# A change to a kernel

A Trainium2 kernel in Tile for eight cores. Each change is traced through the code before it is run; then its result is given, and at the end why.

## The inputs

From the reference program:

~~~python
D_MODEL = 2048
BATCH = 1
SEQ = 256
DEPTH = 1
A_HEADS = 8
A_HEAD_DIM = 128
A_WIDTH = A_HEADS * A_HEAD_DIM
MOBA_BLOCK = 256
MOBA_TOPK = 3
MOBA_Q_CHUNK = 16
ROPE_THETA = 500000.0
ROPE_DIM = A_HEAD_DIM // 4
R_HEADS = 8
R_KEY_DIM = 128
R_VAL_DIM = 128
R_KWIDTH = R_HEADS * R_KEY_DIM
R_VWIDTH = R_HEADS * R_VAL_DIM
R_CHUNK = 64
N_BRANCH = 2
D_FF = 4 * D_MODEL
D_IN = 3 * A_WIDTH + 2 * R_KWIDTH + 2 * R_VWIDTH + N_BRANCH * D_MODEL
EPS = 1e-6
kernel_name = "hybrid_moba_hgrn2_gated_merge_block"
_drawn_inputs = setup_float32
def setup_float32(seed: int = 0) -> dict:
    key = jax.random.key(0)
    ks = jax.random.split(key, 16)
    f32 = jnp.float32
    def nrm(k, shape, fan_in):
        return jax.random.normal(k, shape, f32) * (fan_in ** -0.5)
    def gain(k, shape):
        return 1.0 + 0.02 * jax.random.normal(k, shape, f32)
    return {
        "x": jax.random.normal(ks[0], (BATCH, SEQ, D_MODEL), f32),
        "w_in": nrm(ks[1], (DEPTH, D_MODEL, D_IN), D_MODEL),
        "b_gate": 0.02 * jax.random.normal(ks[2], (DEPTH, N_BRANCH, D_MODEL), f32),
        "attn_norm_g": gain(ks[3], (DEPTH, D_MODEL)),
        "q_norm_g": gain(ks[4], (DEPTH, A_HEAD_DIM)),
        "k_norm_g": gain(ks[5], (DEPTH, A_HEAD_DIM)),
        "hgrn_lb_logits": 0.5 * jax.random.normal(ks[6], (DEPTH + 1, R_KWIDTH), f32),
        "hgrn_out_norm_g": gain(ks[7], (DEPTH, R_VAL_DIM)),
        "w_up_a": nrm(ks[8], (DEPTH, A_WIDTH, D_MODEL), A_WIDTH),
        "w_up_r": nrm(ks[9], (DEPTH, R_VWIDTH, D_MODEL), R_VWIDTH),
        "w_out": nrm(ks[10], (DEPTH, D_MODEL, D_MODEL), D_MODEL),
        "mlp_norm_g": gain(ks[11], (DEPTH, D_MODEL)),
        "w_mlp1": nrm(ks[12], (DEPTH, D_MODEL, D_FF), D_MODEL),
        "w_mlp2": nrm(ks[13], (DEPTH, D_FF, D_MODEL), D_FF),
    }
def setup_float32(seed=0):
    import zlib
    import numpy as np
    out = dict(_drawn_inputs(seed))
    spreads = {}
    factors = {'b_gate': 8.0,
     'attn_norm_g': 7.369,
     'q_norm_g': 8.0,
     'k_norm_g': 8.0,
     'hgrn_lb_logits': 2.976,
     'hgrn_out_norm_g': 31.956,
     'mlp_norm_g': 9.127}
    for name, (base, spread) in spreads.items():
        noise = np.random.default_rng([zlib.crc32(name.encode()), seed]).standard_normal(out[name].shape)
        drawn = base * np.exp(spread * noise) if base else spread * noise
        out[name] = jnp.asarray(drawn.astype(out[name].dtype))
    for name, factor in factors.items():
        out[name] = (out[name] * factor).astype(out[name].dtype)
    return out
def setup_inputs():
    return {k: jnp.asarray(v).astype(jnp.bfloat16) for k, v in setup_float32(0).items()}
~~~

## The kernel

This version passes the check below. Parts that the changes do not touch are left out, as marked.

~~~python
import numpy as np
import concourse.bass as bass
from concourse import mybir
from concourse.libnrt import PhysicalAddress, logical_to_physical_core_id
from concourse.replica_groups import get_dma_mask_from_physical
BF = mybir.dt.bfloat16
F32 = mybir.dt.float32
U8 = mybir.dt.uint8
ACT = mybir.ActivationFunctionType
ALU = mybir.AluOpType
AX = mybir.AxisListType
EPS = 1e-6
CORES = ("core_a", "core_b", "hbm")
def input_shard_spec():
    return {
        "w_up_a": (None, None, CORES),
        "w_up_r": (None, None, CORES),
        "w_out": (None, None, CORES),
        "w_mlp1": (None, None, CORES),
        "b_gate": (None, None, CORES),
# ... lines 21 to 26 stand in the diff
    ang = pos[:, None] * inv[None, :]
    cos = np.cos(ang).astype(np.float32).reshape(2, 128, 16)
    sin = np.sin(ang).astype(np.float32).reshape(2, 128, 16)
    rope = np.concatenate([cos, cos, -sin, sin], axis=2).transpose(1, 0, 2)
# ... lines 31 to 38 left out
def _after(tc, later, first):
    tc.add_manual_dep(
        later.ins, first.ins.name,
        mybir.DependencyInfo(mybir.DependencyClass.Sync, mybir.DependencyReason.DATA),
        reason="a load issued behind an exchange",
    )
def kernel(tc, ins, outs):
    nc = tc.nc
    out = outs[0]
    V, S, G, T = nc.vector, nc.scalar, nc.gpsimd, nc.tensor
# ... lines 49 to 51 left out
    steps = []
    def at(place):
        def add(fn):
# ... lines 55 to 65 stand in the diff
         tc.sbuf_pool(name="cst", bufs=1) as cst, \
         tc.sbuf_pool(name="wts", bufs=1) as wts, \
         tc.sbuf_pool(name="act", bufs=1) as act, \
# ... lines 69 to 71 left out
        def sb(name, shape, dt=BF, pool=None, **kw):
            return (pool or act).tile(shape, dt, name=name, **kw)
        def mm_bank(name, shape):
            return pmm.tile(shape, F32, name=name, tag="mm")
        def sm_bank(name, shape, dt=F32):
            return psm.tile(shape, dt, name=name, tag="sm")
        e1 = [sb(f"e1_{b}", [128, 256]) for b in range(2)]
        r1 = [sb(f"r1_{b}", [128, 8, 256]) for b in range(2)]
        e2 = [sb(f"e2_{h}", [128, 2, 128]) for h in range(2)]
        r2 = [sb(f"r2_{h}", [128, 8, 2, 128]) for h in range(2)]
        e3 = [sb(f"e3_{h}", [128, 2, 128]) for h in range(2)]
# ... lines 83 to 96 stand in the diff
                for arm in tc.SwitchCoreId([mybir.EngineType.Pool], n=128):
                    even = arm.logical - arm.logical % 2
                    n = 0
                    for head in range(2):
# ... lines 101 to 103 left out
                        cc.remote_dma(dst[:, arm.logical % 2], src[:, head], remote_sem=sem_of[id(dst)],
                                      pid=to.pnc, routing_id=to.rid, dma_engine_mask=mask)
                cc.wait_inc(sem_of[id(dst)], n, acquire=[dst[:]])
            def gather(dst, src, pat="R p a t -> S p R a t"):
                n = cc.remote_dma_broadcast_einops(dst[:], src[:], remote_sem=sem_of[id(dst)], repeat=pat)
                cc.wait_inc(sem_of[id(dst)], n, acquire=[dst[:]])
# ... lines 110 to 113 left out
            nc.scalar.dma_start(out=vec[0:16, :], in_=ins["attn_norm_g"][0, :].rearrange("(k p) -> k p", p=128))
# ... lines 115 to 118 left out
            pid = nc.sync.partition_id()
            ident = sb("ident", [128, 128], pool=cst)
# ... lines 121 to 142 left out
            G.affine_select(out=causal[:], in_=causal[:], compare_op=ALU.is_ge, fill=-1e30, base=0, pattern=[[-1, 128]], channel_multiplier=1)
            def rsqrt(dst, src, mult, n):
                G.tensor_scalar(dst, src, mult, EPS, ALU.mult, ALU.add)
                G.tensor_tensor(dst, dst, mhalf[:, 0:n], ALU.pow)
            win = ins["w_in"]
            par = pid % 2
            def load_in(dst, col, width, a=0, n=16):
                return nc.sync.dma_start(out=dst[:, a:a + n, :], in_=win[0, a * 128:(a + n) * 128, bass.ds(pid * width + col, width)].rearrange("(k p) c -> p k c", p=128))
            def load_pair(dst, even_col, odd_col, a):
                c = pid * 128 + even_col + par * (odd_col - 128 - even_col)
                return nc.sync.dma_start(out=dst[:, a * 8:a * 8 + 8, :], in_=win[0, a * 1024:(a + 1) * 1024, bass.ds(c, 256)].rearrange("(k p) c -> p k c", p=128))
            def load_k(dst, src, a, n=8):
                return nc.sync.dma_start(out=dst[:, a * n:a * n + n, :], in_=src[a * n * 128:(a + 1) * n * 128, :].rearrange("(k p) c -> p k c", p=128))
            wA = sb("wA", [128, 16, 256], pool=wts, tag="w8_0")
            wB = sb("wB", [128, 16, 256], pool=wts, tag="w8_1")
            wC = sb("wC", [128, 16, 256], pool=wts, tag="wig")
            wG = sb("wG", [128, 16, 128], pool=wts)
            wg = [sb(f"wg{b}", [128, 16, 256], pool=wts, tag=f"w8_{2 + b}") for b in range(2)]
            for a in range(2):
# ... lines 162 to 175 stand in the diff
                    T.matmul(pwm[:], warm[:, 0:128], warm[:], start=True, stop=True)
            at(9.1)(_)
            banks = {}
            col = sb("col", [128, 32], F32, pool=cst)
            @at(12.3)
            def _():
                pv = sm_bank("pv", [128, 16], BF)
                T.transpose(pv[:], vec[0:16, :], ident[0:16, 0:16])
                V.tensor_copy(col[:, 0:16], pv[:])
            hT = sb("hT", [128, 16, 256])
            ss = sb("ss", [128, 2, 2], F32)
            rs = sb("rs", [128, 2], F32)
# ... lines 188 to 191 left out
            def turn(c, h):
# ... lines 193 to 195 left out
                pu = pmm.tile([128, 8 - m, 128], BF, name="pt2", tag="mm")
# ... lines 197 to 205 left out
            def _():
                for h in range(2):
                    S.activation(junk[h], x[h][:, 0:1024], ACT.Square, accum_out=ss[:, h, 0:1])
            dg = sb("dg", [128, 2, 128], F32, tag="tgt10")
            @at(16.5)
            def _():
                S.activation(junk[2], x[0][:, 1024:2048], ACT.Square, accum_out=ss[:, 0, 1:2])
                V.scalar_tensor_tensor(junk[3], x[1][:, 1024:2048], 1.0, x[1][:, 1024:2048], ALU.mult, ALU.mult, accum_out=ss[:, 1, 1:2])
                G.tensor_tensor(rs[:], ss[:, :, 0], ss[:, :, 1], ALU.add)
                rsqrt(rs[:], rs[:], 1.0 / 2048, 2)
            @at(19.0)
            def _():
                for h in range(2):
                    V.tensor_scalar(dg[:, h, :], identf[:], rs[:, h:h + 1], None, ALU.mult)
                G.tensor_scalar(rsh[:], rs[:], 0.5, 0.0, ALU.mult, ALU.add)
# ... lines 221 to 227 stand in the diff
                    T.matmul(prb[:, h, :], ones_f[:], dg[:, h, :], start=True, stop=True)
                S.copy(RB[:], prb[:].rearrange("p h t -> p (h t)"))
# ... lines 230 to 244 stand in the diff
                S.activation(lb[:, 3:4], lb[:, 3:4], ACT.Tanh, scale=0.5)
                V.tensor_scalar(hb[:], col[:, 16:20], 0.5, None, ALU.mult)
# ... lines 247 to 258 stand in the diff
                V.tensor_copy(mg[:], pv3[:])
            def proj_calls(w, c0, ps, t0=0, n=256, ks=range(16)):
                return [((lambda k=k: (ps(), w[:, k, c0:c0 + 128], hT[:, k, t0:t0 + n])), dict(start=(k == 0), stop=(k == 15))) for k in ks]
            def tok_calls(w, ps, h):
                return [((lambda k=k: (ps(), hT[:, k, h * 128:(h + 1) * 128], w[:, k, :])), dict(start=(k == 0), stop=(k == 15))) for k in range(16)]
            def open_bank(place, key, shape):
                at(place)(lambda: banks.__setitem__(key, mm_bank(key, shape)))
            def bank(key):
                return lambda: banks[key][:]
# ... lines 268 to 289 stand in the diff
                    if h == 0:
                        S.copy(dst, pB[:])
                    else:
# ... lines 293 to 323 stand in the diff
            f = sb("f", [128, 256], F32)
            KS = sb("KS", [128, 256], F32)
            Q = sb("Q", [128, 256], F32)
            QP = sb("QP", [128, 256], F32)
            tq = sb("tq", [128, 256], F32, tag="tgt11")
            tf = sb("tf", [128, 256], F32, tag="tgt00")
            QKd = sb("QKd", [128, 2, 256])
            tots = sb("tots", [128, 256], F32, tag="tgt01")
            AT7 = sb("AT7", [128, 128])
# ... lines 333 to 348 stand in the diff
                for h in range(2):
                    T.matmul(pd[:, h, :], QKd[:, 1, h * 128:(h + 1) * 128], QKd[:, 0, h * 128:(h + 1) * 128], start=True, stop=True)
                banks["pd"] = pd
            at(25.8)(lambda: V.copy_predicated(AT[:], masks[:, 7:8, :].to_broadcast([128, 2, 128]), banks["pd"][:]))
# ... lines 353 to 360 left out
            def level(l, place):
                c = 1 << l
                nb = 128 // c
                X = {}
                def copies():
                    X[0] = sb("X", [128, 256], pool=rot, tag="X", bufs=4)
                    S.copy(v4(X[0], c)[:, :, 0, :], v4(KS, c)[:, :, 0, :])
                    S.copy(v4(X[0], c)[:, :, 1, :], v4(QP, c)[:, :, 1, :])
                def grow():
                    t = tot(l)
                    V.tensor_tensor(v4(KS, c)[:, :, 0, :], v4(KS, c)[:, :, 0, :], t[:, :, 1:2].to_broadcast([128, nb, c]), ALU.mult)
                    V.tensor_tensor(v4(QP, c)[:, :, 1, :], v4(QP, c)[:, :, 1, :], t[:, :, 0:1].to_broadcast([128, nb, c]), ALU.mult)
                    if l < 6:
                        V.tensor_tensor(tot(l + 1).rearrange("p b w -> p (b w)"), t[:, :, 0], t[:, :, 1], ALU.mult)
                def product():
                    if l == 7:
                        p = sm_bank("pa7", [128, 128])
                        T.matmul(p[:], X[0][:, 0:128], X[0][:, 128:256], start=True, stop=True)
                        S.copy(AT7[:], p[:])
                        return
                    p = sm_bank("pa", [128, 2, 64])
                    for h in range(2):
                        T.matmul(p[:, h, :], X[0][:, h * 128:(h + 1) * 128],
                                 X[0][:, h * 128:(h + 1) * 128].rearrange("p (b w c) -> p b w c", w=2, c=c)[:, :, 1, :], start=True, stop=True)
                    X[1] = p
                def merge():
                    def hi(ap):
                        return ap.rearrange("p h (b w c) -> p h b w c", w=2, c=c)[:, :, :, 1, :]
                    nbh = nb // 2
# ... lines 390 to 402 stand in the diff
            sqr = sb("sqr", [128, 2], F32)
            nsq = sb("nsq", [128, 2], F32)
            ra = sb("ra", [128, 2, 2, 32], F32)
# ... lines 406 to 412 stand in the diff
                return rope[:, :, lo:lo + n].unsqueeze(1).to_broadcast([128, 2, 2, n])
            @at(26.3)
            def _():
                G.tensor_tensor(rqk[:], rB[:, :, 256:258], rs2[:].unsqueeze(1).to_broadcast([128, 2, 2]), ALU.mult)
# ... lines 417 to 429 stand in the diff
                    T.transpose(pq[:, h * 128:(h + 1) * 128], qg[:, 0, h, :], identf[:])
# ... lines 431 to 437 stand in the diff
                    T.matmul(pk[:, h * 128:(h + 1) * 128], qg[:, 1, h, :], dgk[:, h, :], start=True, stop=True)
                S.copy(qkT[:, 1, :], pk[:])
            mx = sb("mx", [128, 2], F32)
            ls = sb("ls", [128, 2], F32)
# ... lines 442 to 472 stand in the diff
                T.matmul(po[:, 1, :], rC[:, 1, 0, :], prT[:, 1, :], start=True, stop=False)
                T.matmul(po[:, 1, :], rC[:, 1, 1, :], prT[:, 2, :], start=False, stop=True)
                S.copy(e1[0][:], po[:].rearrange("p h t -> p (h t)"))
# ... lines 476 to 482 stand in the diff
                T.matmul(por[:, 0, :], AT[:, 0, :], rC[:, 0, 0, :], start=True, stop=True)
                T.matmul(por[:, 1, :], AT[:, 1, :], rC[:, 0, 1, :], start=True, stop=False)
                T.matmul(por[:, 1, :], AT7[:], rC[:, 0, 0, :], start=False, stop=True)
                for h in range(2):
# ... lines 487 to 509 stand in the diff
                key = f"pgt{h}{b}"
                open_bank(place - 0.01, key, [128, 2, 128])
                for j in range(2):
                    mms(place + 1.05 * j, proj_calls(wg[b], j * 128, (lambda j=j: banks[key][:, j, :]), h * 128, 128), 0.066)
                @at(place + 2.15)
                def _():
                    gs = sb("gs", [128, 2, 128], F32, pool=rot)
                    V.tensor_tensor(gs[:], banks[key][:], RB[:, ts].unsqueeze(1).to_broadcast([128, 2, 128]), ALU.mult)
# ... lines 518 to 550 stand in the diff
                    for j in range(2):
                        T.transpose(pxo[:, j, h * 128:(h + 1) * 128], xo[:, h, j * 128:(j + 1) * 128], ident[:])
                S.copy(xoT[:], pxo[:])
            x1T = sb("x1T", [128, 2, 256], F32, tag="j0")
            def out_proj(place, h):
                ts = slice(h * 128, (h + 1) * 128)
                def run():
# ... lines 558 to 615 stand in the diff
                V.tensor_tensor(dst, ur[:], ur[:], ALU.mult)
# ... lines 617 to 639 stand in the diff
                    V.tensor_copy(e4[h][:, n * 512:(n + 1) * 512], pn[:])
            def alltoall(h):
                inc = cc.remote_dma_broadcast_einops(r4[h][:], e4[h][:], remote_sem=sem_of[id(r4[h])], rearrange="R p (S c) -> S p R c")
# ... lines 643 to 668 stand in the diff
~~~

## The check

Each version is built for the chip and then run in the instruction-level simulator with its race detector on. The run must end, and the outputs must be finite and agree with the reference within bounds. A version can fail by a data race, a semaphore race, a deadlock, NaN or inf, wrong values, a read of memory that it has not written, or a refusal by the build. The simulator fills memory that was never written with NaN and refuses most reads of bytes that still belong to an earlier tile. Tile gives a tile its slot at its first write; tiles of one tag take their slots in the order in which the code first writes them, while other ready work may be reordered; a deadlock over slots is found when the kernel is built.

## Change 1, to the kernel above

~~~diff
--- before.py
+++ after.py
@@ -21,6 +21,18 @@
         "mlp_norm_g": (None, CORES),
         "hgrn_lb_logits": (None, CORES),
     }
+P2, P3, P4, P5, P6 = 31.8, 39.0, 45.4, 51.0, 67.8
+LEVELS = ((23.0, 24.4, 25.0), (23.7, 25.0, 25.9), (25.1, 26.1, 26.6), (25.8, 26.7, 27.3),
+          (26.7, 27.6, 28.3), (27.6, 28.2, 29.0), (28.4, 29.1, 29.9), (29.2, 29.8, 0))
+LOADS_C = (18.6, 19.6)
+LOADS_G = (22.4, 23.1, 24.6, 25.3)
+LOADS_GATE = ((26.2, 27.6), (29.4, 31.0))
+LOADS_UP = (34.2, 36.8)
+LOADS_OUT = (38.8, 41.8)
+LOADS_XO = 43.0
+LOADS_W1 = ((43.8, 0, 0), (47.4, 0, 1), (51.4, 1, 0), (52.6, 1, 1), (54.0, 2, 0), (55.5, 2, 1), (57.0, 3, 0), (58.5, 3, 1))
+LOADS_W2L = ((60.0, 0, 0), (61.5, 0, 1), (63.0, 1, 0), (64.5, 1, 1), (66.0, 2, 0), (67.5, 2, 1))
+LOADS_W2G = ((69.2, 0), (70.8, 1))
 def _tables():
     pos = np.arange(256, dtype=np.float32)
     inv = (500000.0 ** (-np.arange(0, 32, 2, dtype=np.float32) / 32)).astype(np.float32)
@@ -55,11 +67,19 @@
             steps.append((place, len(steps), fn))
             return fn
         return add
+    last = {}
+    def mm(*args, **kw):
+        last["pe"] = T.matmul(*args, **kw)
+    def paced(place, *loads):
+        def run():
+            for load in loads:
+                _after(tc, load(), last["pe"])
+        steps.append((place, len(steps), run))
     def mms(place, calls, each, size=4):
         for i in range(0, len(calls), size):
             def run(part=calls[i:i + size]):
                 for args, kw in part:
-                    T.matmul(*args(), **kw)
+                    mm(*args(), **kw)
             steps.append((place + i * each, len(steps), run))
     ET = mybir.EngineType
     with tc.manual_schedule(engines={ET.PE, ET.DVE, ET.Activation, ET.Pool, ET.SP}), \
@@ -83,14 +103,14 @@
         r3 = [sb(f"r3_{h}", [128, 8, 2, 128]) for h in range(2)]
         eq = sb("eq", [128, 2], F32)
         rq = sb("rq", [128, 8, 2], F32)
-        eu = [sb(f"eu_{i}", [128, 2, 256]) for i in range(2)]
-        ru = [sb(f"ru_{i}", [128, 8, 2, 256]) for i in range(2)]
+        eu = sb("eu", [128, 2, 256])
+        ru = sb("ru", [128, 8, 2, 256])
         r4 = [sb(f"r4_{h}", [128, 8, 256]) for h in range(2)]
         r5 = [sb(f"r5_{h}", [128, 8, 256]) for h in range(2)]
         rA = sb("rA", [128, 2, 256], F32)
         rB = sb("rB", [128, 2, 258], F32)
         rC = sb("rC", [128, 2, 2, 128])
-        shared = [rA, rB, rC] + r1 + r2 + r3 + [rq] + ru + r4 + r5
+        shared = [rA, rB, rC] + r1 + r2 + r3 + [rq, ru] + r4 + r5
         with tc.collective(replica_groups=[list(range(8))], shared_outs=[t[:] for t in shared], sems=len(shared)) as cc:
             sem_of = {id(t): cc.sems[i] for i, t in enumerate(shared)}
             def pair_swap(dst, src):
@@ -162,14 +182,28 @@
                 load_pair(wA, 4096, 3072, a)
             for a in range(2):
                 load_pair(wB, 0, 1024, a)
-            load_pair(wC, 5120, 2048, 0)
             xo = sb("xo", [128, 2, 256])
             wupt = sb("wupt", [128, 2, 8, 256], pool=wts, tag="wup")
             wo = sb("wo", [128, 16, 256], pool=wts)
             w1 = [sb(f"w1_{i}", [128, 16, 256], pool=wts) for i in range(2)]
             up_names = ("w_up_a", "w_up_r")
+            def load_up(b):
+                return nc.sync.dma_start(out=wupt[:, b], in_=ins[up_names[b]][0].rearrange("(k p) c -> p k c", p=128))
+            def load_xo():
+                return nc.sync.dma_start(out=xo[:], in_=ins["x"][0, :, bass.ds(pid * 256, 256)].rearrange("(h p) c -> p h c", p=128))
             def load_w1(i, a):
                 return load_k(w1[i], ins["w_mlp1"][0, :, i * 256:(i + 1) * 256], a)
+            for a in range(2):
+                paced(LOADS_C[a], lambda a=a: load_pair(wC, 5120, 2048, a))
+            for q in range(4):
+                paced(LOADS_G[q], lambda q=q: load_in(wG, 6144, 128, q * 4, 4))
+            for b in range(2):
+                for a in range(2):
+                    paced(LOADS_GATE[b][a], lambda b=b, a=a: load_in(wg[1 - b], (9216, 7168)[b], 256, a * 8, 8))
+            for b in range(2):
+                paced(LOADS_UP[b], lambda b=b: load_up(b))
+                paced(LOADS_OUT[b], lambda b=b: load_k(wo, ins["w_out"][0], b))
+            paced(LOADS_XO, load_xo)
             def _():
                 pwm = mm_bank("pwm", [128, 256])
                 for i in range(14):
@@ -221,7 +255,7 @@
                 G.tensor_tensor(rs2[:], rs[:], rs[:], ALU.mult)
                 G.tensor_scalar(rs2[:], rs2[:], 1.0 / 128, 0.0, ALU.mult, ALU.add)
             RB = sb("RB", [128, 256], F32)
-            @at(19.65)
+            @at(20.0)
             def _():
                 prb = sm_bank("prb", [128, 2, 128])
                 for h in range(2):
@@ -230,15 +264,18 @@
             hb = sb("hb", [128, 4], F32, pool=cst)
             lb = sb("lb", [128, 4], F32, pool=cst)
             gains = sb("gains", [128, 3, 128], F32, pool=cst)
-            @at(19.75)
+            @at(20.05)
             def _():
                 pv2 = sm_bank("pv2", [128, 25], BF)
                 T.transpose(pv2[:], vec[:], ident[0:25, 0:25])
+                banks["pv2"] = pv2
+            @at(21.5)
+            def _():
                 pg = sm_bank("pg", [128, 3, 128])
                 for j in range(3):
                     T.matmul(pg[:, j, :], ident[0:25, 22 + j:23 + j].to_broadcast([25, 128]), vec[:], start=True, stop=True)
-                banks["pv2"], banks["pg"] = pv2, pg
-            @at(20.8)
+                banks["pg"] = pg
+            @at(20.95)
             def _():
                 V.tensor_copy(col[:, 16:25], banks["pv2"][:, 16:25])
                 V.tensor_tensor(lb[:, 3:4], col[:, 20:21], col[:, 21:22], ALU.subtract)
@@ -247,12 +284,12 @@
                 V.tensor_scalar(lb[:, 0:1], lb[:, 3:4], 0.25, 0.75, ALU.mult, ALU.add)
                 V.tensor_scalar(lb[:, 1:2], lb[:, 3:4], -0.25, 0.25, ALU.mult, ALU.add)
                 V.tensor_scalar(lb[:, 2:3], lb[:, 3:4], 0.25, -0.25, ALU.mult, ALU.add)
-            @at(23.3)
+            @at(25.9)
             def _():
                 S.copy(gains[:, 0:2, :], banks["pg"][:, 0:2, :])
                 S.activation(gains[:, 2, :], banks["pg"][:, 2, :], ACT.Copy, scale=0.25)
             mg = sb("mg", [128, 2], F32, pool=cst)
-            @at(40.0)
+            @at(P2 + 1.0)
             def _():
                 pv3 = sm_bank("pv3", [128, 2], BF)
                 T.transpose(pv3[:], vec2[:], ident[0:2, 0:2])
@@ -268,22 +305,19 @@
             sA = sb("sA", [128, 2, 256], F32, tag="j0")
             sB = sb("sB", [128, 2, 258], F32, tag="j1")
             sC = sb("sC", [128, 2, 2, 128], tag="j2")
-            marks = {}
             for a in range(2):
                 open_bank(15.4, f"pA{a}", [128, 256])
                 mms(15.5 + a * 1.05, proj_calls(wA, a * 128, bank(f"pA{a}"), ks=range(8)), 0.131)
                 mms(17.6 + a * 1.05, proj_calls(wA, a * 128, bank(f"pA{a}"), ks=range(8, 16)), 0.131)
-                @at(20.3 + a * 0.3)
+                @at(18.4 + a * 1.05)
                 def _(a=a):
-                    marks["A"] = V.tensor_tensor(sA[:, a, :], banks[f"pA{a}"][:], RB[:], ALU.mult)
-            @at(20.9)
+                    S.copy(sA[:, a, :], banks[f"pA{a}"][:])
+            @at(19.6)
             def _():
                 pair_swap(rA, sA)
-                _after(tc, load_pair(wC, 5120, 2048, 1), marks["A"])
-                _after(tc, load_in(wG, 6144, 128, 0, 8), marks["A"])
             for h in range(2):
-                open_bank(20.05 + h * 2.3, f"pB{h}", [128, 2, 128])
-                mms(20.1 + h * 2.3, tok_calls(wB, bank(f"pB{h}"), h), 0.135)
+                open_bank(19.45 + h * 2.65, f"pB{h}", [128, 2, 128])
+                mms(19.5 + h * 2.65, tok_calls(wB, bank(f"pB{h}"), h), 0.135)
                 def evac(h=h):
                     pB = banks[f"pB{h}"]
                     dst = sB[:, :, h * 128:(h + 1) * 128]
@@ -293,31 +327,26 @@
                         V.tensor_copy(dst, pB[:])
                     for a in range(2):
                         jk = sb("jk", [128, 128], pool=rot)
-                        marks["B"] = S.activation(jk[:], pB[:, a, :], ACT.Square, accum_out=sB[:, a, 256 + h:257 + h])
-                at((22.85, 24.8)[h])(evac)
-            @at(25.3)
+                        S.activation(jk[:], pB[:, a, :], ACT.Square, accum_out=sB[:, a, 256 + h:257 + h])
+                at((22.4, 24.45)[h])(evac)
+            @at(24.6)
             def _():
                 pair_swap(rB, sB)
-                _after(tc, load_in(wG, 6144, 128, 8, 8), marks["B"])
-                _after(tc, load_in(wg[0], 7168, 256, 0, 8), marks["B"])
             for h in range(2):
-                open_bank(24.75 + h * 2.4, f"pC{h}", [128, 2, 128])
-                mms(24.8 + h * 2.4, tok_calls(wC, bank(f"pC{h}"), h), 0.14)
-                @at(27.3 + h * 2.4)
+                open_bank(24.35 + h * 2.65, f"pC{h}", [128, 2, 128])
+                mms(24.4 + h * 2.65, tok_calls(wC, bank(f"pC{h}"), h), 0.16)
+                @at(26.9 + h * 2.75)
                 def _(h=h):
-                    marks["C"] = S.activation(sC[:, :, h, :], banks[f"pC{h}"][:], ACT.Copy, scale=rs[:, h:h + 1])
-            @at(29.8)
+                    S.activation(sC[:, :, h, :], banks[f"pC{h}"][:], ACT.Copy, scale=rs[:, h:h + 1])
+            @at(29.7)
             def _():
                 pair_swap(rC, sC)
-                _after(tc, load_in(wg[0], 7168, 256, 8, 8), marks["C"])
-                for a in range(2):
-                    _after(tc, load_in(wg[1], 9216, 256, a * 8, 8), marks["C"])
             tg = sb("tg", [128, 2, 128], F32)
             gg = sb("gg", [128, 2, 128], F32)
             for h in range(2):
-                open_bank(29.5 + h * 1.2, f"pG{h}", [128, 128])
-                mms(29.6 + h * 1.2, tok_calls(wG, bank(f"pG{h}"), h), 0.07)
-                @at(30.85 + h * 1.2)
+                open_bank(29.65 + h * 1.1, f"pG{h}", [128, 128])
+                mms(29.7 + h * 1.1, tok_calls(wG, bank(f"pG{h}"), h), 0.07)
+                @at(31.2 + h * 0.7)
                 def _(h=h):
                     S.activation(tg[:, h, :], banks[f"pG{h}"][:], ACT.Tanh, scale=rsh[:, h:h + 1])
                     V.scalar_tensor_tensor(gg[:, h, :], tg[:, h, :], 1.0, gains[:, 2, :], ALU.add, ALU.mult)
@@ -333,16 +362,18 @@
             masks_v = masks[:]
             @at(21.4)
             def _():
+                V.tensor_tensor(rA[:, 0, :], rA[:, 0, :], RB[:], ALU.mult)
                 S.activation(tf[:], rA[:, 0, :], ACT.Tanh, scale=0.5)
+                V.tensor_tensor(rA[:, 1, :], rA[:, 1, :], RB[:], ALU.mult)
                 S.activation(tq[:], rA[:, 1, :], ACT.Tanh, scale=0.5)
-                S.activation(KS[:], tf[:], ACT.Identity, bias=lb[:, 1:2], scale=lb[:, 2:3])
+                G.tensor_scalar(KS[:], tf[:], lb[:, 2:3], lb[:, 1:2], ALU.mult, ALU.add)
                 V.tensor_scalar(f[:], tf[:], lb[:, 1:2], lb[:, 0:1], ALU.mult, ALU.add)
                 V.scalar_tensor_tensor(Q[:], tq[:], 1.0, rA[:, 1, :], ALU.add, ALU.mult)
                 V.tensor_tensor(QP[:], Q[:], f[:], ALU.mult)
                 G.tensor_copy(QKd[:, 0, :], Q[:])
-            @at(24.05)
-            def _():
-                S.activation(QKd[:, 1, :], tf[:], ACT.Identity, bias=lb[:, 1:2], scale=lb[:, 2:3])
+            @at(21.45)
+            def _():
+                G.tensor_scalar(QKd[:, 1, :], tf[:], lb[:, 2:3], lb[:, 1:2], ALU.mult, ALU.add)
             @at(25.0)
             def _():
                 pd = sm_bank("pd", [128, 2, 128])
@@ -390,13 +421,13 @@
                     V.copy_predicated(
                         hi(AT[:]), hi(masks[:, l:l + 1, :].to_broadcast([128, 2, 128])),
                         X[1][:].rearrange("p h (b c) -> p h b c", c=c))
-                at(place)(copies)
+                at(place[0])(copies)
                 if l < 7:
-                    at(place + 0.1)(grow)
-                    at(place + 1.35)(merge)
-                at(place + 0.75)(product)
-            for l in range(8):
-                level(l, 22.85 + 0.75 * l)
+                    at(place[0] + 0.1)(grow)
+                    at(place[2])(merge)
+                at(place[1])(product)
+            for l, place in enumerate(LEVELS):
+                level(l, place)
             scale = 128 ** -0.5
             qg = sb("qg", [128, 2, 2, 128], F32)
             rqk = sb("rqk", [128, 2, 2], F32)
@@ -406,7 +437,7 @@
             rb = sb("rb", [128, 2, 2, 32], F32)
             dgk = sb("dgk", [128, 2, 128], F32, tag="tgt10")
             qkT = sb("qkT", [128, 2, 256], F32)
-            @at(27.3)
+            @at(26.6)
             def _():
                 V.tensor_tensor(qg[:], rB[:, :, 0:256].rearrange("p j (h d) -> p j h d", h=2), gains[:, 0:2, :].unsqueeze(2).to_broadcast([128, 2, 2, 128]), ALU.mult)
             def tab(lo, n):
@@ -417,13 +448,13 @@
                 rsqrt(rqk[:].rearrange("p j h -> p (j h)"), rqk[:].rearrange("p j h -> p (j h)"), 1.0, 4)
                 G.tensor_tensor(rqk[:], rqk[:], rs[:].unsqueeze(1).to_broadcast([128, 2, 2]), ALU.mult)
                 G.tensor_scalar(sqr[:], rqk[:, 0, :], scale, 0.0, ALU.mult, ALU.add)
-            @at(28.2)
+            @at(27.1)
             def _():
                 V.tensor_tensor(ra[:], qg[:, :, :, 0:32], tab(0, 32), ALU.mult)
                 V.tensor_tensor(rb[:, :, :, 0:16], qg[:, :, :, 16:32], tab(32, 16), ALU.mult)
                 V.tensor_tensor(rb[:, :, :, 16:32], qg[:, :, :, 0:16], tab(48, 16), ALU.mult)
                 V.tensor_tensor(qg[:, :, :, 0:32], ra[:], rb[:], ALU.add)
-            @at(28.9)
+            @at(28.4)
             def _():
                 pq = sm_bank("pq", [128, 256])
                 for h in range(2):
@@ -431,7 +462,7 @@
                 V.tensor_copy(qkT[:, 0, :], pq[:])
                 for h in range(2):
                     S.activation(dgk[:, h, :], identf[:], ACT.Copy, scale=rqk[:, 1, h:h + 1])
-            @at(29.5)
+            @at(29.15)
             def _():
                 pk = sm_bank("pk", [128, 256])
                 for h in range(2):
@@ -442,31 +473,31 @@
             pr = sb("pr", [128, 2, 256])
             for h in range(2):
                 n = 128 * (h + 1)
-                @at(30.3 + 0.35 * h)
+                @at(30.0 + 0.35 * h)
                 def _(h=h, n=n):
                     sc = sm_bank("sc", [128, 256])
                     banks[f"sc{h}"] = sc
                     T.matmul(sc[:, 0:n], qkT[:, 0, h * 128:(h + 1) * 128], qkT[:, 1, 0:n], start=True, stop=False, skip_group_check=True)
                     T.matmul(sc[:, n - 128:n], ident[:], causal[:], start=False, stop=True, skip_group_check=True)
-                @at(30.8 + 0.5 * h)
+                @at(30.3 + 0.5 * h)
                 def _(h=h, n=n):
                     sc = banks[f"sc{h}"]
                     V.tensor_reduce(mx[:, h:h + 1], sc[:, 0:n], AX.X, ALU.max)
                     V.scalar_tensor_tensor(nsq[:, h:h + 1], mx[:, h:h + 1], -1.0, sqr[:, h:h + 1], ALU.mult, ALU.mult)
                     S.activation(pr[:, h, 0:n], sc[:, 0:n], ACT.Exp, bias=nsq[:, h:h + 1], scale=sqr[:, h:h + 1], accum_out=ls[:, h:h + 1])
-                @at(31.8 + 0.5 * h)
+                @at(31.1 + 0.2 * h)
                 def _(h=h, n=n):
                     V.reciprocal(ls[:, h:h + 1], ls[:, h:h + 1])
                     V.tensor_scalar(pr[:, h, 0:n], pr[:, h, 0:n], ls[:, h:h + 1], None, ALU.mult)
             prT = sb("prT", [128, 3, 128], tag="prT")
-            @at(33.0)
+            @at(32.2)
             def _():
                 pp = sm_bank("pp", [128, 3, 128], BF)
                 T.transpose(pp[:, 0, :], pr[:, 0, 0:128], ident[:])
                 T.transpose(pp[:, 1, :], pr[:, 1, 0:128], ident[:])
                 T.transpose(pp[:, 2, :], pr[:, 1, 128:256], ident[:])
                 V.tensor_copy(prT[:], pp[:])
-            @at(33.6)
+            @at(32.75)
             def _():
                 po = sm_bank("po", [128, 2, 128])
                 T.matmul(po[:, 0, :], rC[:, 1, 0, :], prT[:, 0, :], start=True, stop=True)
@@ -476,7 +507,7 @@
             so = sb("so", [128, 2], F32)
             ro = sb("ro", [128, 2], F32)
             orn = sb("orn", [128, 2, 128], tag="orn")
-            @at(30.9)
+            @at(31.6)
             def _():
                 por = sm_bank("por", [128, 2, 128])
                 banks["por"] = por
@@ -487,23 +518,18 @@
                     jk2 = sb("jk2", [128, 128], pool=rot)
                     S.activation(jk2[:], por[:, h, :], ACT.Square, scale=0.5, accum_out=so[:, h:h + 1])
                 rsqrt(ro[:], so[:], 1.0 / 128, 2)
-            @at(32.6)
+            @at(34.0)
             def _():
                 for h in range(2):
                     V.scalar_tensor_tensor(orn[:, h, :], banks["por"][:, h, :], ro[:, h:h + 1], gg[:, h, :], ALU.mult, ALU.mult)
                 pot = sm_bank("pot", [128, 2, 128], BF)
                 for h in range(2):
                     T.transpose(pot[:, h, :], orn[:, h, :], ident[:])
-                marks["e1"] = V.tensor_copy(e1[1][:], pot[:].rearrange("p h t -> p (h t)"))
+                V.tensor_copy(e1[1][:], pot[:].rearrange("p h t -> p (h t)"))
                 gather(r1[1], e1[1], "R p t -> S p R t")
-            @at(34.2)
+            @at(33.0)
             def _():
                 gather(r1[0], e1[0], "R p t -> S p R t")
-                for b in (1, 0):
-                    _after(tc, nc.sync.dma_start(out=wupt[:, b], in_=ins[up_names[b]][0].rearrange("(k p) c -> p k c", p=128)), marks["e1"])
-                _after(tc, nc.sync.dma_start(out=xo[:], in_=ins["x"][0, :, bass.ds(pid * 256, 256)].rearrange("(h p) c -> p h c", p=128)), marks["e1"])
-                for a in range(2):
-                    _after(tc, load_k(wo, ins["w_out"][0], a), marks["e1"])
             tgt = {}
             def gate(place, h, b):
                 ts = slice(h * 128, (h + 1) * 128)
@@ -518,33 +544,31 @@
                     t = tgt[h, b] = sb(f"tgt{h}{b}", [128, 2, 128], F32, tag=f"tgt{h}{b}")
                     for j in range(2):
                         S.activation(t[:, j, :], gs[:, j, :], ACT.Tanh, bias=hb[:, 2 * b + j:2 * b + j + 1], scale=0.5)
-            gate(32.0, 0, 0)
-            gate(34.3, 1, 0)
-            gate(36.5, 0, 1)
-            gate(38.7, 1, 1)
-            def up_merge(place, h, load):
+            gate(P2, 0, 1)
+            gate(P2 + 2.1, 0, 0)
+            gate(P2 + 4.2, 1, 1)
+            gate(P3 + 2.0, 1, 0)
+            def up_merge(place, h):
                 ts = slice(h * 128, (h + 1) * 128)
                 m = []
                 def branch(b):
                     pu = mm_bank("pu", [128, 2, 128])
                     for j in range(2):
                         for k in range(8):
-                            T.matmul(pu[:, j, :], wupt[:, b, k, j * 128:(j + 1) * 128], r1[b][:, k, ts], start=(k == 0), stop=(k == 7))
+                            mm(pu[:, j, :], wupt[:, b, k, j * 128:(j + 1) * 128], r1[b][:, k, ts], start=(k == 0), stop=(k == 7))
                     mb = sb(f"mb{b}", [128, 2, 128], F32, pool=rot, tag=f"mb{b}")
                     V.scalar_tensor_tensor(mb[:], tgt[h, b][:], 1.0, pu[:], ALU.add, ALU.mult)
                     m.append(mb)
                 def send():
-                    mark = V.tensor_tensor(e2[h][:], m[0][:], m[1][:], ALU.add)
+                    V.tensor_tensor(e2[h][:], m[0][:], m[1][:], ALU.add)
                     gather(r2[h], e2[h])
-                    for i, a in load:
-                        _after(tc, load_w1(i, a), mark)
-                at(place)(lambda: branch(1))
-                at(place + 1.05)(lambda: branch(0))
+                at(place)(lambda: branch(0))
+                at(place + 1.05)(lambda: branch(1))
                 at(place + 2.1)(send)
-            up_merge(41.0, 0, [])
-            up_merge(43.2, 1, [(0, 0), (0, 1)])
+            up_merge(P3, 0)
+            up_merge(P3 + 4.2, 1)
             xoT = sb("xoT", [128, 2, 256], F32, tag="j3")
-            @at(45.4)
+            @at(P3 + 6.35)
             def _():
                 pxo = sm_bank("pxo", [128, 2, 256], BF)
                 for h in range(2):
@@ -558,58 +582,56 @@
                     pw = mm_bank("pw", [128, 2, 128])
                     for j in range(2):
                         for k in range(16):
-                            T.matmul(pw[:, j, :], wo[:, k, j * 128:(j + 1) * 128], r2[h][:, k // 2, k % 2, :], start=(k == 0), stop=(k == 15))
+                            mm(pw[:, j, :], wo[:, k, j * 128:(j + 1) * 128], r2[h][:, k // 2, k % 2, :], start=(k == 0), stop=(k == 15))
                     V.scalar_tensor_tensor(x1T[:, :, ts], pw[:], 0.5, xoT[:, :, ts], ALU.mult, ALU.add)
-                    marks["e3"] = V.tensor_tensor(e3[h][:], x1T[:, :, ts], mg[:].unsqueeze(2).to_broadcast([128, 2, 128]), ALU.mult)
+                    V.tensor_tensor(e3[h][:], x1T[:, :, ts], mg[:].unsqueeze(2).to_broadcast([128, 2, 128]), ALU.mult)
                     gather(r3[h], e3[h])
                 at(place)(run)
-            out_proj(46.0, 0)
-            out_proj(48.5, 1)
+            out_proj(P4, 0)
+            out_proj(P4 + 3.0, 1)
             w1 += [sb(f"w1_{i}", [128, 16, 256], pool=wts, tag=t) for i, t in ((2, "w8_1"), (3, "wig"))]
-            w2l = [sb(f"w2l_{i}", [128, 2, 2048], pool=wts, tag=t) for i, t in enumerate(("w8_0", "wup"))]
-            w2g = [sb(f"w2g_{i}", [128, 8, 2, 256], pool=wts, tag=f"w8_{2 + i}") for i in range(2)]
-            @at(51.35)
-            def _():
-                mark = marks["e3"]
-                for i in range(1, 4):
-                    for a in range(2):
-                        _after(tc, load_w1(i, a), mark)
-                for i in range(2):
-                    for a in range(2):
-                        _after(tc, nc.sync.dma_start(out=w2l[i][:, a, :], in_=ins["w_mlp2"][0, bass.ds(pid * 1024 + 512 + i * 256 + a * 128, 128), :]), mark)
-                for i in range(2):
-                    for a in range(2):
-                        _after(tc, nc.sync.dma_start(
-                            out=w2g[i][:, :, a, :],
-                            in_=ins["w_mlp2"][0, :, bass.ds(pid * 256, 256)].rearrange("(r f p) c -> f p r c", f=8, p=128)[2 * i + a]), mark)
+            w2l = [sb(f"w2l_{i}", [128, 2, 2048], pool=wts, tag=t) for i, t in enumerate(("w8_0", "w8_2", "w8_3"))]
+            w2g = sb("w2g", [128, 8, 2, 256], pool=wts, tag="wup")
+            def load_w2l(i, a):
+                return nc.sync.dma_start(out=w2l[i][:, a, :], in_=ins["w_mlp2"][0, bass.ds(pid * 1024 + 256 + i * 256 + a * 128, 128), :])
+            def load_w2g(a):
+                return nc.sync.dma_start(
+                    out=w2g[:, :, a, :],
+                    in_=ins["w_mlp2"][0, :, bass.ds(pid * 256, 256)].rearrange("(r f p) c -> f p r c", f=8, p=128)[a])
+            for p, i, a in LOADS_W1:
+                paced(p, lambda i=i, a=a: load_w1(i, a))
+            for p, i, a in LOADS_W2L:
+                paced(p, lambda i=i, a=a: load_w2l(i, a))
+            for p, a in LOADS_W2G:
+                paced(p, lambda a=a: load_w2g(a))
             sx = sb("sx", [128, 2, 258], F32, tag="j1")
             r2s = sb("r2s", [128, 2], F32)
             x1 = sb("x1", [128, 2, 256], F32, tag="j2")
-            @at(51.3)
+            @at(P5 + 4.0)
             def _():
                 S.activation(sx[:, :, 0:256], x1T[:], ACT.Square)
+            @at(P5 + 6.3)
+            def _():
                 pss = sm_bank("pss", [128, 2])
                 for h in range(2):
                     for j in range(2):
                         T.matmul(pss[:, h:h + 1], sx[:, j, h * 128:(h + 1) * 128], ones_f[:, 0:1], start=(j == 0), stop=(j == 1))
-                V.tensor_copy(eq[:], pss[:])
-                gather(rq, eq, "R p a -> S p R a")
-            @at(60.0)
-            def _():
                 px1 = sm_bank("px1", [128, 2, 2, 128])
                 for h in range(2):
                     for j in range(2):
                         T.transpose(px1[:, h, j, :], x1T[:, j, h * 128:(h + 1) * 128], identf[:])
+                V.tensor_copy(eq[:], pss[:])
                 S.copy(x1[:], px1[:].rearrange("p h j c -> p h (j c)"))
-            @at(64.0)
+                gather(rq, eq, "R p a -> S p R a")
+            @at(P6 + 5.0)
             def _():
                 V.tensor_reduce(r2s[:], rq[:].rearrange("p r h -> p h r"), AX.X, ALU.add)
                 V.tensor_scalar(r2s[:], r2s[:], 1.0 / 2048, EPS, ALU.mult, ALU.add)
                 V.reciprocal(r2s[:], r2s[:])
-            ul = sb("ul", [128, 4, 256])
+            ul = sb("ul", [128, 6, 256])
             def up_mm(f, h, ps):
                 for k in range(16):
-                    T.matmul(ps, w1[f // 2][:, k, (f % 2) * 128:(f % 2) * 128 + 128], r3[h][:, k // 2, k % 2, :], start=(k == 0), stop=(k == 15))
+                    mm(ps, w1[f // 2][:, k, (f % 2) * 128:(f % 2) * 128 + 128], r3[h][:, k // 2, k % 2, :], start=(k == 0), stop=(k == 15))
             def relu2(dst, ps, n):
                 ur = sb(f"ur{n}", [128, n], F32, pool=rot)
                 S.activation(ur[:], ps, ACT.Relu)
@@ -617,23 +639,23 @@
             def half_tile(f, h):
                 ps = mm_bank("pmh", [128, 128])
                 up_mm(f, h, ps[:])
-                relu2(eu[f // 2][:, f % 2, h * 128:(h + 1) * 128], ps[:], 128)
-            for i, (f_, h) in enumerate(((0, 0), (1, 0), (0, 1), (1, 1), (2, 0), (3, 0), (2, 1), (3, 1))):
-                at(52.0 + 1.05 * i)(lambda f_=f_, h=h: half_tile(f_, h))
-            at(56.3)(lambda: gather(ru[0], eu[0]))
-            at(60.5)(lambda: gather(ru[1], eu[1]))
+                dst = eu[:, f, :] if f < 2 else ul[:, f - 2, :]
+                relu2(dst[:, h * 128:(h + 1) * 128], ps[:], 128)
             def full_tile(f):
                 pm = mm_bank("pm", [128, 2, 128])
                 for h in range(2):
                     up_mm(f, h, pm[:, h, :])
-                relu2(ul[:, f - 4, :], pm[:].rearrange("p h t -> p (h t)"), 256)
-            for f_ in range(4, 8):
-                at(60.4 + 2.1 * (f_ - 4))(lambda f_=f_: full_tile(f_))
+                relu2(ul[:, f - 2, :], pm[:].rearrange("p h t -> p (h t)"), 256)
+            for i, (f_, h) in enumerate(((0, 0), (1, 0), (0, 1), (1, 1))):
+                at(P5 + 1.05 * i)(lambda f_=f_, h=h: half_tile(f_, h))
+            at(P5 + 4.3)(lambda: gather(ru, eu))
+            for f_ in range(2, 8):
+                at(P5 + 2.1 * f_)(lambda f_=f_: full_tile(f_))
             e4 = [sb(f"e4_{h}", [128, 2048], tag=f"xe{h}") for h in range(2)]
             def down_local(h, n):
                 pn = mm_bank("pn", [128, 512])
-                for f in range(4):
-                    T.matmul(pn[:], ul[:, f, h * 128:(h + 1) * 128], w2l[f // 2][:, f % 2, n * 512:(n + 1) * 512], start=(f == 0), stop=(f == 3))
+                for f in range(6):
+                    mm(pn[:], ul[:, f, h * 128:(h + 1) * 128], w2l[f // 2][:, f % 2, n * 512:(n + 1) * 512], start=(f == 0), stop=(f == 5))
                 if n % 2 == 0:
                     S.copy(e4[h][:, n * 512:(n + 1) * 512], pn[:])
                 else:
@@ -643,26 +665,32 @@
                 cc.wait_inc(sem_of[id(r4[h])], inc, acquire=[r4[h][:]])
             for h in range(2):
                 for n in range(4):
-                    at(69.0 + 4.2 * h + 1.05 * n)(lambda h=h, n=n: down_local(h, n))
-                at(73.2 + 4.2 * h)(lambda h=h: alltoall(h))
+                    at(P6 + 6.3 * h + 1.57 * n)(lambda h=h, n=n: down_local(h, n))
+                at(P6 + 6.3 + 6.3 * h)(lambda h=h: alltoall(h))
+            P7 = P6 + 12.6
             e5 = [sb(f"e5_{h}", [128, 256], tag=t) for h, t in enumerate(("prT", "orn"))]
             def down_shared(h):
                 pz = mm_bank("pz", [128, 256])
                 banks[f"pz{h}"] = pz
-                for f in range(4):
+                for f in range(2):
                     for r in range(8):
-                        T.matmul(pz[:], ru[f // 2][:, r, f % 2, h * 128:(h + 1) * 128], w2g[f // 2][:, r, f % 2, :], start=(f == 0 and r == 0), stop=(f == 3 and r == 7))
-            def fold(h):
+                        mm(pz[:], ru[:, r, f, h * 128:(h + 1) * 128], w2g[:, r, f, :], start=(f == 0 and r == 0), stop=(h == 0 and f == 1 and r == 7))
+                if h == 1:
+                    for r in range(8):
+                        mm(pz[:], ident[:], r4[h][:, r, :], start=False, stop=(r == 7))
+            @at(P7 - 1.5)
+            def _():
                 red = sb("red", [128, 256], F32, pool=rot, tag="mb0")
-                V.tensor_reduce(red[:], r4[h][:].rearrange("p r c -> p c r"), AX.X, ALU.add)
-                V.scalar_tensor_tensor(x1[:, h, :], red[:], r2s[:, h:h + 1], x1[:, h, :], ALU.mult, ALU.add)
+                V.tensor_reduce(red[:], r4[0][:].rearrange("p r c -> p c r"), AX.X, ALU.add)
+                V.scalar_tensor_tensor(x1[:, 0, :], red[:], r2s[:, 0:1], x1[:, 0, :], ALU.mult, ALU.add)
             def finish(h):
                 V.scalar_tensor_tensor(e5[h][:], banks[f"pz{h}"][:], r2s[:, h:h + 1], x1[:, h, :], ALU.mult, ALU.add)
                 gather(r5[h], e5[h], "R p f -> S p R f")
+            def store(h):
                 nc.sync.dma_start(out=out[0, h * 128:(h + 1) * 128, :], in_=r5[h][:].rearrange("p r c -> p (r c)"))
             for h in range(2):
-                at(77.5 + 4.2 * h)(lambda h=h: down_shared(h))
-                at(77.6 + 4.2 * h)(lambda h=h: fold(h))
-                at(81.7 + 4.2 * h)(lambda h=h: finish(h))
+                at(P7 + 2.1 * h)(lambda h=h: down_shared(h))
+                at(P7 + 2.1 + 3.1 * h)(lambda h=h: finish(h))
+                at(P7 + 6.5 + h)(lambda h=h: store(h))
             for _, _, fn in sorted(steps, key=lambda s: s[:2]):
                 fn()
~~~

### Trace

1. The diff in order.
   - New place constants P2..P6, LEVELS and LOADS_*.
   - `mm` and `paced` helpers over `last["pe"]`.
   - `eu`/`ru` become one buffer each, and `shared` loses one entry.
   - wC, wG, wg, wupt, wo and xo loads become paced.
   - prb/pv2/pg/gains/mg are moved, and pg gets its own step.
   - sA is sent unscaled, and rA is multiplied by RB on arrival.
   - KS and QKd[:,1] go to GpSimd.
   - Levels, q/k work, softmax and gates are re-timed, and branch order is swapped.
   - w1/w2l/w2g tags change: w2l has three tiles, w2g one.
   - ul becomes [128,6,256], pss and px1 share a step, and pz for h=1 takes r4[1] through `ident`. Stores are split off.

2. Pacing. Is `last["pe"]` set before its first use? The first paced step is 18.6; `mms(15.5...)` calls `mm` at 15.5. Steps run sorted by place, so the key exists. Each load gets a dependence on an already issued matmul. Every PE wait on a load concerns a load issued earlier still. All edges point backwards in emission order, so SP and PE form no cycle.

3. Loads before reads.
   - wC at 18.6 and 19.6, read at 24.4.
   - wG in four parts: q=0 fills 0:4, q=3 fills 12:16 from rows 1536:2048; last at 25.3, read at 29.7.
   - Gate b=0 fills wg[1] from column 9216 at 26.2 and 27.6; `gate(P2, 0, 1)` reads wg[1] at 31.8. b=1 fills wg[0] from 7168 at 29.4 and 31.0; read at 33.9.
   - wupt at 34.2 and 36.8, read at 39.0. wo at 38.8 and 41.8, read at 45.4. xo at 43.0, read at 45.35.
   - w1[0] at 43.8 and 47.4, read at 51.0. w1[1] by 52.6, read by tile 2 at 55.2. w1[2] by 55.5, read at 59.4. w1[3] by 58.5, read at 63.6.
   - w2l by 67.5, read at 67.8. w2g by 70.8, read at 80.4.
   Every read follows its write in emission, so Tile sees the true dependence.

4. Weight tags, one slot each. w8_1: wB, last read about 22.6, then w1_2 at 54.0. wig: wC, about 27.5, then w1_3 at 57.0. w8_0: wA, 18.8, then w2l_0 at 60.0. w8_2: wg[0], last read by `gate(P3 + 2.0, 1, 0)` near 42.3, then w2l_1 at 63.0. w8_3: wg[1], near 37.3, then w2l_2 at 66.0. wup: wupt, 44.25, then w2g at 69.2. Each tile is 8 KiB per partition, as its predecessor was. Space shrinks: eu/ru drop 9 KiB and ul gains 1 KiB.

5. Scaling of A. Does the receiver hold the factor? RB covers all 256 tokens on every core, written by `S.copy(RB[:]...)` at 20.0. rA arrives through the wait in `pair_swap` at 19.6. At 21.4 VectorE scales rA[:,0] before Tanh reads it, then rA[:,1] before tq and Q. The product is the same. lb is filled at 20.95, before `G.tensor_scalar(KS...)`; both scalars are fp32 [128,1] in SBUF, and no PSUM operand reaches GpSimd. tf*lb2+lb1 equals the Identity form. QKd[:,1] at 21.45 precedes pd at 25.0.

6. Levels. Copies and grows go 23.0/23.1, 23.7/23.8, 25.1/25.2, and so to 28.4/28.5, then copies 29.2; each grow precedes the next copies. X has four slots and at most two are live: X0 23.0–24.4, X1 23.7–25.0. AT is finished by merge 6 at 29.9 and AT7 at 29.8; por reads both at 31.6.

7. "sm" banks. pg is now live 21.5–25.9. At 25.0 the insertion order is pd, merge 0, product 1, so pg, pa0 and pd overlap: three banks. Is there a cycle? Only a pool with fewer than three would need a closer look, since pg's reader at 25.9 (ScalarE) and merge 0 (VectorE) are emitted later, though on other engines than pd's write. The `psm` count is left out. PSUM has eight banks shared with `pmm`, and the old order visibly needed two. Not settled by printed lines; nothing shows a refusal. Later peaks are two: por 31.6–34.0 beside pp, po and pv3 in turn.

8. "mm" banks. pA1 is evacuated at 19.45, pB0 first written at 19.5. pB0 lasts to 22.4 and pB1 starts at 22.15: two. pC0 beside pB1: two. pG1 (read 31.9) beside pgt01: two. The old order needed two as well (pC1 beside pG0), so no growth shows here.

9. Attention. gains at 25.9 precede qg at 26.6; rqk at 26.3 precedes dgk at 28.4; rope 27.1, pq 28.4, pk 29.15, sc 30.0 and 30.35, exp 30.3 and 30.8, normalise 31.1 and 31.3, transposes 32.2, po 32.75, gather 33.0. gg at 31.2 and 31.9 precedes orn at 34.0. Both r1 gathers precede 39.0.

10. Gates. tgt[0,1] at 33.95, tgt[0,0] at 36.05, tgt[1,1] at 38.15, tgt[1,0] at 43.15. `up_merge(P3 + 4.2, 1)` runs branch 0 at 43.2, so the dictionary key exists by 0.05. The slot sharers tf, tq, tots and dgk are last used before 31 by the printed lines. The sum m[0]+m[1] does not depend on branch order.

11. MLP. Half tiles at 51.0..54.15 fill eu[:,0] and eu[:,1] for both h; gather at 55.3. Full tiles f=2..7 write ul[:, 0..5]. w2l rows for f=2 are `pid*1024+256`; for f=7 (i=2, a=1) pid*1024+896 = pid*1024+7*128. w2g takes index a from the eight-way f axis, matching ru[:, r, f]. Six local and two shared tiles make eight, none twice.

12. Final sum. h=0: `stop` at f=1, r=7; the fold at 78.9 adds r4[0] after its wait at 74.1, with r2s from 72.8 and x1 from 57.3. h=1: sixteen matmuls with no stop, then eight with bf16 `ident` and r4[1][:, r, :], the last with stop. They stay in one bank and one group, opened by a single start. r4[1] is acquired near 80.4, the read is at 82.5. `finish(1)` multiplies the whole by r2s and adds x1, and no fold touches h=1. At 82.5 `finish(0)` is inserted before `down_shared(1)`. Stores at 86.9 and 87.9 follow each r5 wait.

13. Collectives. `shared` has 15 entries with a semaphore each, and each is used once per core in one Pool order, so no wait can be met by another buffer's increments. Removing ru[1] takes its gather and wait together.

14. The riskiest new access is the accumulation of r4[1] into pz, closed by `acquire=[r4[h][:]]` and the continued group. The remaining doubt is the unseen "sm" slot count against three live banks. The forecast is a pass.

Verdict before the run: it passes the check (chance of passing: 83 in 100).

### Result

The version passed the check.

## Why change 1 passed

A near version read memory that it had not written, or went out of bounds:

~~~text
concourse.bass_interp.WorkerFailure: Worker process crashed during simulation: 1 (exit code 1), 2 (exit code 1), 3 (exit code 1), 4 (exit code 1), 5 (exit code 1), 6 (exit code 1), 7 (exit code 1), 8 (exit code 1)
Worker 1 raised RuntimeError: Attempt to read data for sbuf tensor w2l_2_247 (id: 104) accessed memory that's potentially conflicting with
- wg1_186 (line 93, id: 47)
(The other workers' errors are in this exception's `raised`, and on stderr.)
~~~

From that version to this one:

~~~diff
--- before.py
+++ after.py
@@ -31,7 +31,7 @@
 LOADS_OUT = (38.8, 41.8)
 LOADS_XO = 43.0
-LOADS_W1 = ((43.8, 0, 0), (47.4, 0, 1), (51.4, 1, 0), (52.6, 1, 1), (55.5, 2, 0), (56.8, 2, 1), (58.4, 3, 0), (60.0, 3, 1))
-LOADS_W2L = ((61.6, 0, 0), (63.2, 0, 1), (64.6, 1, 0), (66.4, 1, 1), (68.0, 2, 0), (69.6, 2, 1))
-LOADS_W2G = ((71.2, 0), (72.8, 1))
+LOADS_W1 = ((43.8, 0, 0), (47.4, 0, 1), (51.4, 1, 0), (52.6, 1, 1), (54.0, 2, 0), (55.5, 2, 1), (57.0, 3, 0), (58.5, 3, 1))
+LOADS_W2L = ((60.0, 0, 0), (61.5, 0, 1), (63.0, 1, 0), (64.5, 1, 1), (66.0, 2, 0), (67.5, 2, 1))
+LOADS_W2G = ((69.2, 0), (70.8, 1))
 def _tables():
     pos = np.arange(256, dtype=np.float32)
~~~

The closest call is the load schedule of `w2l[2]`. `down_local(0, 0)` is emitted at P6 = 67.8 and loops `for f in range(6)`; at f = 4 and 5 it reads `w2l[f // 2]`, that is `w2l[2]`. In this version `LOADS_W2L` ends with `(66.0, 2, 0), (67.5, 2, 1)`. `sorted(steps, key=lambda s: s[:2])` therefore emits both halves before the first matmul, the later one by 0.3. Tile sees a write before a read and orders the pair.

The near version differs only in load places, and there the same two entries stand at 68.0 and 69.6. The matmuls at 67.8 come first, while the tile has had no write. Its tag `w8_3` has one slot, last filled by `wg1`. The message names exactly that pair, `w2l_2_247` and `wg1_186`; it does not print the reading instruction, which is likely the f = 4 matmul of `down_local(0, 0)`.

The other moved entries were early enough there too: `w1[2]` ended at 56.8 for a read at 59.4, `w1[3]` at 60.0 for 63.6, `w2l[0]` at 63.2 and `w2l[1]` at 66.4 for 67.8, and `w2g` at 72.8 for 80.4.

The deciding rule, that a tile gets its slot at its first write and that the simulator refuses most reads of bytes that still belong to an earlier tile, comes from the check's statement and the message.

On a chip. No chip run of this version is shown, and a pass in the simulator leaves that open.

The trace in hindsight. The forecast was right. Step 3 decided it with "w2l by 67.5, read at 67.8", though step 14 ranks the `r4[1]` accumulation as riskiest.

Step 4 is false in five places, because `mms` adds `i * each` with i counted in calls (last i = 12, or 4 for an eight-call part):
- wB "last read about 22.6": 22.15 + 12 × 0.135 = 23.77.
- wC "about 27.5": 27.05 + 12 × 0.16 = 28.97.
- wA "18.8": 18.65 + 4 × 0.131 = 19.174.
- wg[0] "near 42.3": 42.05 + 12 × 0.066 = 42.842.
- wg[1] "near 37.3": 37.842.

All still precede the reuse of their slots.

Step 1 is also false where it says that the `w1` tags change: the line that gives `w1[2]` and `w1[3]` the tags `w8_1` and `wig` is an unchanged line of the diff, and only the tags of `w2l` and `w2g` change.

Step 7 left the `psm` count open; the pass shows only that the build found no deadlock over its slots, not how many there are. Step 8 did not use the unseen `pmm` count: it found no growth over the old order.

To carry over. When loads become steps sorted by place, compare the place of each tile's last load with the first step that reads it, including reads by a loop's highest index such as f = 4 and 5 here.
